# Two-layer decoder with stick-breaking attention, gated linear attention and routed experts

A Trainium2 kernel in Tile, and a series of changes to it. Each change is traced through the code, then its result is given.

Each of two layers runs `mixer`, then `moe`, on 512 tokens of width 1024. In `mixer`, `scores` builds key-by-query logits in a PSUM bank, takes a softplus into `t`, and `weigh` subtracts suffix sums of it with the `nU` and `n1` matmuls before `AF.Exp`; the gated linear attention and the `ada` modulation chains share TensorE, VectorE, ScalarE and GpSimd with it. In `moe`, a router numbers the tokens of 32 experts, GpSimd gathers their rows from `xg`, and sixteen expert pairs pass through `gather`, `hidden`, `down` and the one-hot matmuls of `combine` or `combine_last`. Every tag owns a fixed number of slots or PSUM banks, and a tile that finds none of them free waits at its first write until an earlier tile of its tag is released. Data dependences are tracked by the framework, and `keep_in_program_order`, used by `pm` and `kept_dma`, fixes the relative order of chosen instructions.

## The inputs

The reference program's inputs, by name, type and shape:

~~~text
x: float32 [1, 512, 1024]
c: float32 [1, 1024]
w_ada: float32 [2, 1024, 6144]
b_ada: float32 [2, 6144]
norm_mix: float32 [2, 1024]
norm_ffn: float32 [2, 1024]
w_in: float32 [2, 1024, 3088]
w_gk2: float32 [2, 16, 256]
b_gk: float32 [2, 256]
q_gain: float32 [2, 64]
k_gain: float32 [2, 64]
gla_gain: float32 [2, 128]
w_out: float32 [2, 1024, 1024]
w_router_grp: float32 [2, 1024, 4]
b_router_grp: float32 [2, 4]
w_router_exp: float32 [2, 1024, 32]
b_router_exp: float32 [2, 32]
w_gate: float32 [2, 4, 8, 1024, 256]
w_up: float32 [2, 4, 8, 1024, 256]
w_down: float32 [2, 4, 8, 256, 1024]
~~~

## The kernel

This version passes the check below. Parts that the changes do not touch are left out, as marked.

~~~python
import math
from contextlib import ExitStack
import concourse.bass as bass
import concourse.tile as tile
from concourse import mybir
from concourse.bass import ds
from concourse._compat import with_exitstack
F = mybir.dt.float32
R = mybir.dt.float32r
BF = mybir.dt.bfloat16
I32 = mybir.dt.int32
U32 = mybir.dt.uint32
AF = mybir.ActivationFunctionType
OP = mybir.AluOpType
AX = mybir.AxisListType
PSUM = bass.MemoryType.PSUM
D, S, L = 1024, 512, 2
P = 128
NT, KT = S // P, D // P
EPS = 1e-6
SBW, GKW, GVW, RANK, NIN = 512, 256, 512, 16, 3088
NE, FE, CAP = 32, 256, 64
NX = 16
@with_exitstack
def hybrid_decoder_kernel(ctx, tc, x, c, w_ada, b_ada, norm_mix, norm_ffn, w_in, w_gk2, b_gk, q_gain,
# ... lines 26 to 28 left out
    const = ctx.enter_context(tc.tile_pool(name="const", bufs=1))
    tiny = ctx.enter_context(tc.tile_pool(name="tiny", bufs=2))
    dram = ctx.enter_context(tc.tile_pool(name="dram", bufs=1, space=bass.MemoryType.DRAM))
    V, A, G, T, SY = nc.vector, nc.scalar, nc.gpsimd, nc.tensor, nc.sync
    def slots(pool, tag, bufs, size):
        def get(shape, dt=F, name=None):
            n = 2 if dt == BF else 4
            for d in shape[1:]:
                n *= d
            assert n <= size, (tag, shape)
            return pool.tile(shape, dt, name=name or tag, tag=tag, bufs=bufs)
        return get
    xq = slots(const, "xq", 2, 8192)
    gts = slots(const, "gate_f", 1, 4096)
    small = slots(const, "junk", 1, 1024)
    psum = [None]
    def psum_pool(name):
        if psum[0]:
            psum[0].__exit__(None, None, None)
        psum[:] = [tc.tile_pool(name=name, bufs=1, space=PSUM, reuse_waits="tile")]
        psum.append(psum[0].__enter__())
    def bank(name, tag, bufs, shape=None):
        return psum[1].tile(shape or [P, 512], F, name=name, tag=tag, bufs=bufs)
    def acc(name="acc"):
        return bank(name, "acc", 4)
    def att(name="att"):
        return bank(name, "att", 3)
    def misc(name="misc", shape=None):
        return bank(name, "misc", 1, shape)
    def mm(o, a, b, start, stop):
        T.matmul(o, a, b, start=start, stop=stop, skip_group_check=True)
    def pm(o, a, b, start, stop):
        tc.keep_in_program_order(T.matmul(o, a, b, start=start, stop=stop, skip_group_check=True))
    def keep_warm(b, n):
        ps = bank("warm", "y", 2)
        for _ in range(n):
            pm(ps[:, 0:b.shape[-1]], ident, b, True, True)
    def kept_dma(eng, o, a):
        tc.keep_in_program_order(eng.dma_start(o, a))
    def along(src, offset, n):
        return bass.AP(tensor=src.tensor, offset=src.offset + offset, ap=[[0, P], [1, n]])
    def split(src, hi, lo, eng=V):
        A.activation(hi, src, AF.Copy)
        eng.tensor_tensor(lo, src, hi.bitcast(F), op=OP.subtract)
    def rsqrt(o, a, eps, eng=A):
        V.tensor_scalar(a, a, eps, None, op0=OP.add)
        t = tiny.tile(list(o.shape), F, name="newton")
        if eng is A:
            A.activation(t, a, AF.Ln)
            A.activation(o, t, AF.Exp, scale=-0.5)
        else:
            tc.keep_in_program_order(eng.tensor_tensor(o, a, neg_half[:, 0:o.shape[1]], op=OP.pow))
        V.tensor_tensor(t, o, o, op=OP.mult)
        V.scalar_tensor_tensor(t, t, -0.5, a, op0=OP.mult, op1=OP.mult)
        V.scalar_tensor_tensor(o, t, 1.5, o, op0=OP.add, op1=OP.mult)
    def load_x(src, eng):
        xt = []
        v = src.rearrange("(t p) d -> p t d", p=P)
        for i in range(2):
            t = xq([P, 2, D], name="x")
            eng.dma_start(t, v[:, 2 * i:2 * i + 2])
            xt.append(t)
        return xt
    def dump(name, ap):
        if dbg is not None and name in dbg:
            SY.dma_start(dbg[name], ap)
    ints = gts([P, D], I32, name="ints")
    jp_i = ints[:, 0:128]
    G.iota(jp_i, pattern=[[1, P]], base=0, channel_multiplier=-1)
    jp = ints[:, 512:640].bitcast(F)
    V.tensor_copy(jp, jp_i)
    ident = const.tile([P, P], F, name="ident")
    V.tensor_scalar(ident, jp, 0.0, None, op0=OP.is_equal)
    nU = const.tile([P, P], R, name="nU")
    V.tensor_scalar(nU, jp, 0.0, -1.0, op0=OP.is_le, op1=OP.mult)
    n1 = const.tile([P, P], R, name="n1")
    V.tensor_scalar(n1, jp, 0.0, -1.0, op0=OP.mult, op1=OP.add)
    ident_b, negm_b = const.tile([P, P], BF, name="ident_b"), const.tile([P, 2, P], BF, name="negm_b")
    V.tensor_copy(ident_b, ident)
    for j in range(2):
        V.tensor_scalar(negm_b[:, j], jp, 0.0, -2.0 ** 60, op0=OP.is_le, op1=OP.mult)
    ones = const.tile([P, P], F, name="ones")
    V.memset(ones, 1.0)
    neg_half = const.tile([P, NT], F, name="neg_half")
    V.memset(neg_half, -0.5)
    after_b = const.tile([P, P], BF, name="after_b")
    V.tensor_scalar(after_b, jp, 0.0, None, op0=OP.is_gt)
    ones_b = const.tile([P, P], BF, name="ones_b")
    V.memset(ones_b, 1.0)
    glam = const.tile([P, P], F, name="glam")
    V.tensor_scalar(glam, jp, 0.0, None, op0=OP.is_ge)
    V.memset(glam[0:64, 64:128], 0.0)
    sel = ints[:, 896:1024].bitcast(F)
# ... lines 122 to 126 left out
    iota = const.tile([P, 256], F, name="iota")
    V.tensor_copy(iota, io_i)
    iota16, iota144 = const.tile([P, 8], F, name="iota16"), const.tile([P, NE], F, name="iota144")
# ... lines 130 to 133 left out
    tok = const.tile([P, NT], F, name="tok")
# ... lines 135 to 137 left out
    sid = const.tile([P, NE // 2], F, name="sid")
# ... lines 139 to 141 left out
    thr = const.tile([P, 7], F, name="thr")
    V.tensor_copy(thr, thr_i)
    reset = const.tile([P, 8, 64], BF, name="reset")
    V.memset(reset, 1.0)
    V.memset(reset[:, :, 0:1], 0.0)
    cT = const.tile([P, KT], F, name="cT")
    SY.dma_start(cT, c.rearrange("o (p k) -> p (o k)", k=KT))
    def load_rows():
        rows = rowt[0]([100, P], name="rows")
        for l in range(L):
            for i in range(2):
                r = 32 * l + 16 * i
                kept_dma(SY, rows[r:r + 16], b_ada[l, 3 * D * i:3 * D * i + 2 * D].rearrange("(r p) -> r p", p=P))
        kept_dma(SY, rows[64:80], norm_mix.rearrange("l (k p) -> (l k) p", p=P))
        kept_dma(SY, rows[80:96], norm_ffn.rearrange("l (k p) -> (l k) p", p=P))
        kept_dma(SY, rows[96:100], b_gk.rearrange("l (g p) -> (l g) p", p=P))
        ps = misc("cols")
        T.transpose(ps[:, 0:100], rows, ident[0:100, 0:100])
        V.tensor_copy(cols, ps[:, 0:100])
    def log_exp():
        tc.keep_in_program_order(A.preload_act_table_set("natural_log_exp_and_others"))
    log_exp()
    cs = ints[:, 640:896].bitcast(F).rearrange("p (k m) -> p k m", k=KT)
    ct1 = const.tile([P, KT], F, name="ct1")
    A.activation(ct1, cT, AF.Exp, scale=-1.0)
    A.activation(ct1, ct1, AF.Ln, bias=1.0)
    A.activation(ct1, ct1, AF.Exp, scale=-1.0)
    tc.keep_in_program_order(V.tensor_tensor(ct1, ct1, cT, op=OP.mult))
    V.tensor_copy(cs, ct1[:, :, None].to_broadcast([P, KT, 32]))
    xs = dram.tile([S, D], F, name="xs")
    xg = dram.tile([S, D], F, name="xg")
    mod = [const.tile([P, 6, KT], F, name=f"mod{l}") for l in range(L)]
    gates, gms, rowt = {}, {}, {}
    cols = const.tile([P, 100], F, name="cols")
    bias_r = cols[:, 0:64].rearrange("p (l i k) -> p l i k", l=L, i=4)
    norm_r = cols[:, 64:96].rearrange("p (i l k) -> p i l k", i=2, l=L)
    bgk = cols[:, 96:100]
    halves = {}
    def ada(l, c0, n, raw, bank, at, tails=None):
        vec, half = c0 // D, c0 % D // 512
        src = w_ada[l].rearrange("(p k) n -> p k n", k=KT)
        ws, m = {}, 1024 // n
        for k in range(0, KT, m):
            w = raw([P, m, n], name="wada")
            (kept_dma if tails is None else lambda e, *a: e.dma_start(*a))(SY, w, src[:, k:k + m, c0:c0 + n])
            for i in range(m):
                ws[k + i] = w[:, i]
        yield
        row = rowt[at]([P, n], name="row")
        if tails is None:
            ps = bank("ada")
            for k in range(KT):
                mm(ps[32 * (k % 4):32 * (k % 4) + 32, 0:n], cs[:, k, :], ws[k], k < 4, k >= 4)
            A.copy(row, ps[:, 0:n])
            yield
            ps = bank("adaT")
            for i in range(n // P):
                mm(ps[:, i:i + 1], row[:, P * i:P * i + P], sel[:, 0:1], i == 0, True)
            modulation(l, vec, slice(c0 % D // P, (c0 % D + n) // P), ps)
            yield
            return
        if vec in (2, 5) and not half:
            gates[l, vec] = (gts if vec == 5 else gms[l])([P, D])
            kept_dma(G, gates[l, vec], along(b_ada, l * 6 * D + vec * D, D))
        V.tensor_scalar(row, ws[0], ct1[:, 0:1], None, op0=OP.mult)
        for k in range(1, KT):
            if k % 3 == 0:
                yield
            V.scalar_tensor_tensor(row, ws[k], ct1[:, k:k + 1], row, op0=OP.mult, op1=OP.add)
        yield
        if vec in (2, 5):
            ps = bank("adaT")
            mm(ps, ones, row, True, True)
            g = gates[l, vec][:, 512 * half:512 * half + 512]
            V.tensor_tensor(g, ps, g, op=OP.add)
            yield
        elif half:
            tails.append(tail(l, vec, [halves.pop((l, vec)), row], bank))
        else:
            halves[l, vec] = row
    def modulation(l, vec, k, ps):
        ffn, scale = vec // 3, vec % 3
        m = mod[l][:, 2 * ffn + 1 - scale, k]
        V.tensor_tensor(m, ps[:, 0:k.stop - k.start], bias_r[:, l, 2 * ffn + scale, k], op=OP.add)
        if scale:
            V.scalar_tensor_tensor(m, m, 1.0, norm_r[:, ffn, l, k], op0=OP.add, op1=OP.mult)
            V.tensor_scalar(m, m, math.sqrt(D), None, op0=OP.mult)
    def tail(l, vec, rows, bank):
        ps = bank("sums")
        for h in range(2):
            mm(ps[64 * h:64 * h + 64], ones[:, 0:64], rows[h], True, True)
        A.copy(rows[1], ps)
        v = dram.tile([2, 512], F, name=f"sums{l}{vec}")
        G.dma_start(v, rows[1][0::64])
        yield
        kp = const.tile([KT, P], F, name="kp", tag="kp")
# ... lines 238 to 244 left out
    def square(ss, xt, tt, q):
        junk = small([P, 512], BF, name="junk")
        A.activation(junk, xt[tt // 2][:, tt % 2, 512 * q:512 * q + 512], AF.Square, accum_out=ss[:, q, tt:tt + 1])
    def inv_rms(ss, eng=A):
        rs = tiny.tile([P, NT], F, name="rs")
        sm = tiny.tile([P, NT], F, name="sm")
        V.tensor_tensor(sm, ss[:, 0], ss[:, 1], op=OP.add)
        rsqrt(rs, sm, D * EPS, eng)
        return rs
    def mixer(l, xt, ss, x_src, pool, later):
        kq = slots(pool, "kq", 5, 2048)
        shl = slots(pool, "shl", 7, 2048)
        two_ = slots(pool, "two", 2, 2048)
        ws_ = slots(pool, "ws", 6, 2048)
        hts = slots(pool, "hT", 3, 8192)
        gl = slots(pool, "gl", 6, 2048)
        val = slots(pool, "val", 5, 4096)
        whl = slots(pool, "whl", 6, 2048)
        raw = slots(pool, "raw", 4, 4096)
        s2 = slots(pool, "s2", 4, 2048)
        mixs = slots(pool, "mix", 6, 4096)
        htx = slots(pool, "hX", 1, 8192)
        gms[l] = slots(pool, "gate_m", 1, 4096)
        rowt[l] = slots(pool, "row", 2, 2048)
        for get, n in ((kq, 512), (shl, 512), (two_, 512), (ws_, 512), (hts, 2048), (gl, 512), (val, 1024), (whl, 512),
                       (raw, 1024), (s2, 512), (mixs, 1024), (htx, 2048), (rowt[l], 512)):
            G.memset(get([P, n], name="place")[:, 0:1], 0.0)
        first = {}
        if l == 0:
            for k in range(0, KT, 2):
                first[k] = [ada(l, vec * D + P * k, 256, mixs, misc, l) for vec in (1, 0)]
            xt = [xq([P, 2, D], name="x") for _ in range(2)]
            for tt in range(NT):
                kept_dma(SY, xt[tt // 2][:, tt % 2], x_src[P * tt:P * tt + P, :])
            load_rows()
            for g in first[0]:
                next(g)
        wv = w_in[l].rearrange("(k p) n -> p k n", p=P)
        wo = w_out[l].rearrange("(k p) n -> p k n", p=P)
        gain = const.tile([P, 2], F, name="gain", tag="gain")
# ... lines 285 to 288 left out
        glag = const.tile([P, P], F, name="glag", tag="glag")
        G.dma_start(glag, along(gla_gain, l * P, P))
        wg2 = const.tile([RANK, GKW], F, name="wg2", tag="wg2")
        G.dma_start(wg2, w_gk2[l])
        lrT = const.tile([RANK, S], F, name="lrT", tag="lrT")
# ... lines 294 to 297 left out
        pin = tiny.tile([P, 1], F, name="pin")
# ... lines 299 to 322 left out
        def mixed(i):
            if i // 2 not in mixt:
                if i // 2 == 3:
                    t = htx([P, 2, 2, S], R, name="mixhl")
                    mixt[3] = (t[:, 0], t[:, 1])
                else:
                    mixt[i // 2] = (mixs([P, 2, S], R, name="mixh"), mixs([P, 2, S], R, name="mixl"))
            h, lo = mixt[i // 2]
            return h[:, i % 2], lo[:, i % 2]
# ... lines 332 to 334 left out
        def advance():
            c = chains.pop(0)
            if next(c, "end") != "end":
                chains.append(c)
        def project(cols, n, nb, finish, feature=False, lead=False):
            held, parts, banks = {}, {}, []
            def load(k):
# ... lines 342 to 351 left out
            def prep(k):
                if lead:
                    transposed(k)
                parts[k] = [whl([P, n], R, name="whl") for _ in range(2)]
                split(held.pop(k), *parts[k], G if k % 3 else V)
# ... lines 357 to 376 left out
        def sb_qk(g):
            def finish(banks):
                qk = sbq[g] = xq([P, NT, 8, 64], name="qk")
                so = tiny.tile([P, NT, 8], F, name="sqk")
                ss = tiny.tile([P, NT, 8], F, name="ssq")
# ... lines 382 to 392 left out
        def sb_v(g):
            n = 256 + RANK * g
            def finish(banks):
# ... lines 396 to 399 left out
                if g:
                    lr = tiny.tile([P, NT, RANK], F, name="lr")
# ... lines 402 to 410 left out
        def sb_attend(g):
# ... lines 412 to 414 left out
            def head(hd):
                two = [two_([P, NT, 2, 64]) for _ in range(2)]
                for i in (1, 0):
                    c = 4 * i + hd
                    V.tensor_tensor(two[i], qk[:, :, c:c + 1, :].to_broadcast([P, NT, 2, 64]),
                                    sbr[g][:, :, c:c + 1, None].to_broadcast([P, NT, 2, 64]), op=OP.mult)
                ps = misc("kT")
                for tt in range(NT):
                    T.transpose(ps[:, P * tt:P * tt + P], two[1][:, tt].rearrange("p a d -> p (a d)"), ident)
                ks = kq([P, S], R, name="ks")
                A.activation(ks, ps, AF.Copy, scale=gain[:, 1:2])
                V.scalar_tensor_tensor(ks[64:128], ps[64:128], gain[64:128, 1:2], ks[64:128].bitcast(F),
                                       op0=OP.mult, op1=OP.subtract)
                ps = att("qT")
                for tt in range(NT):
                    T.transpose(ps[:, P * tt:P * tt + P], two[0][:, tt].rearrange("p a d -> p (a d)"), ident)
                qh = kq([P, S], R, name="qh")
                ql = kq([P, S], R, name="ql")
# ... lines 433 to 436 left out
            def scores(hd, u):
                ks, qh, ql, sums, wts = kept[hd]
                blocks, c0 = units[u]
                w = slice(c0, 512)
                nb = len(blocks)
                z = att("z")
                n = 0
                for j, a, b, q0 in blocks:
                    for m in (qh, ql):
                        mm(z[:, a:b], ks[:, P * j:P * j + P], m[:, q0:q0 + b - a], n == 0, False)
                        n += 1
                mm(z[:, c0:c0 + P * nb], ident_b, negm_b[:, 0:nb].rearrange("p n q -> p (n q)"), False, False)
                t = s2([P, 512], name="t")
                A.activation(t[:, w], z[:, w], AF.Abs)
                A.activation(t[:, w], t[:, w], AF.Exp, scale=-1.0)
                A.activation(t[:, w], t[:, w], AF.Ln, bias=1.0)
                V.scalar_tensor_tensor(t[:, w], z[:, w], 0.0, t[:, w], op0=OP.max, op1=OP.add)
                sh = shl([P, 512], R, name="sh")
                sl = shl([P, 512], R, name="sl")
                if u == 0:
                    G.memset(sh[:, 0:P].bitcast(F), 0.0)
                    G.memset(sl[:, 0:P].bitcast(F), 0.0)
                split(t[:, w], sh[:, w], sl[:, w])
                sums.append((sh, sl))
                return z
            def weigh(hd, u, z):
                ks, qh, ql, sums, wts = kept[hd]
                blocks, c0 = units[u]
                w = slice(c0, 512)
                for i in range(2):
                    s = [q[i] for q in sums]
                    if u == 0:
                        mm(z[:, 0:256], nU, s[0][:, 0:256], False, False)
                        mm(z[:, 256:512], nU, s[0][:, 256:512], False, False)
                    else:
                        mm(z[:, w], nU, s[u][:, w], False, False)
                        if u == 2:
                            mm(z[:, 128:512], n1, s[1][:, 128:512], False, False)
                        mm(z[:, 256:512], n1, s[0][:, 256:512], False, False)
                    mm(z[:, 256:512], n1, s[0][:, 0:256], False, i == 1)
                wt = ws_([P, 512], name="w")
                A.activation(wt[:, w], z[:, w], AF.Exp)
                wts.append(wt)
            seg = [(0, 2, 0, 0), (1, 1, 128, 128), (2, 0, 256, 256), (3, 0, 384, 128)]
            def values(pr):
                v = sbv[g]
                po = misc("pv")
                for n, (j, u, q0, c0) in enumerate(seg):
                    for i in range(2):
                        hd = 2 * pr + i
                        mm(po[64 * i:64 * i + 64, q0:512], v[:, j, 64 * hd:64 * hd + 64],
                           kept[hd][4][u][:, c0:c0 + 512 - q0], n == 0, n == 3)
                split(po, *mixed(2 * g + pr))
                done.add(2 * g + pr)
# ... lines 491 to 509 left out
        def gla_gates(g, q, k):
# ... lines 511 to 524 left out
            dec = tiny.tile([P, 8], F, name="dec")
# ... lines 526 to 537 left out
        def gla_qk(g):
            def finish(banks):
                q = gl([P, S], name="gq")
                k = gl([P, S], name="gk")
                A.copy(q, banks[0])
                V.tensor_copy(k, banks[1])
                chains.append(gla_gates(g, q, k))
            project([(3 * SBW + P * g, P), (3 * SBW + GKW + P * g, P)], 256, 2, finish, feature=True)
        def gla_vr(g):
            def finish(banks):
                gv = val([P, NT, 2, P], name="gv")
                gr = val([P, NT, 2, P], name="gr")
                for tt in range(NT):
                    A.copy(gv[:, tt].rearrange("p h d -> p (h d)"), banks[tt][:, 0:256])
                    V.tensor_copy(gr[:, tt].rearrange("p h d -> p (h d)"), banks[tt][:, 256:512])
                gvr[g] = (gv, gr)
                chains.append(gla_attend(g))
            project([(3 * SBW + 2 * GKW + 256 * g, 256), (3 * SBW + 2 * GKW + GVW + 256 * g, 256)], 512, NT, finish)
        def gla_attend(g):
# ... lines 557 to 602 left out
            for h in range(2):
# ... lines 604 to 613 left out
                so, ss = tiny.tile([P, NT], F, name="oso"), tiny.tile([P, NT], F, name="oss")
# ... lines 615 to 631 left out
            def load(n):
                if n % 2 == 0:
                    t = raw([P, 2, 512], name="raw")
                    SY.dma_start(t, wo[:, ks[n]:ks[n] + 2, cols])
                    held[n], held[n + 1], held[n, "raw"] = t[:, 0], t[:, 1], t
            def prep(n):
                if not xr:
                    xr.extend(load_x(x_src, G))
                if n % 2 == 0:
                    t = held[n, "raw"]
                    G.tensor_tensor(t, t, gates[l, 2][:, None, cols].to_broadcast([P, 2, 512]), op=OP.mult)
                parts[n] = (whl([P, 512], R, name="wh"), whl([P, 512], R, name="wl"))
                split(held.pop(n), *parts[n], G if n % 2 else V)
            def product(n, tt):
                mh, ml = mixed(ks[n])
                wh, wl = parts[n]
                t = slice(P * tt, P * tt + P)
                for j, (a, m) in enumerate(((mh[:, t], wh), (mh[:, t], wl), (ml[:, t], wh))):
                    mm(banks[tt], a, m, n == 0 and j == 0, n == len(ks) - 1 and j == 2)
            def add(tt):
                xc = xr[tt // 2][:, tt % 2, cols]
                V.tensor_tensor(xc, banks[tt], xc, op=OP.add)
                if ks[-1] == KT - 1:
                    square(ss, xr, tt, cch)
# ... lines 656 to 691 left out
        ss = tiny.tile([P, 2, NT], F, name="ss")
# ... lines 693 to 715 left out
    def router_weights(l, s2):
        for i in (2, 3):
            v = dram.tile([D], F, name=f"mod{l}{i}")
            G.dma_start(v.rearrange("(k p) -> p k", p=P), mod[l][:, i])
            G.dma_start(mod[l][:, i + 2], v.rearrange("(p k) -> p k", k=KT))
        wr = const.tile([P, KT, 36], F, name="wr", tag="wr")
        kept_dma(G, wr[:, :, 0:4], w_router_grp[l].rearrange("(k p) n -> p k n", p=P))
        kept_dma(G, wr[:, :, 4:36], w_router_exp[l].rearrange("(k p) n -> p k n", p=P))
        lc = const.tile([P, 36], F, name="lc", tag="lc")
# ... lines 725 to 735 left out
    def logits(l, xt, ks, s2):
# ... lines 737 to 739 left out
        for k in ks:
            ps = att("xT")
            for tt in range(NT):
                T.transpose(ps[:, P * tt:P * tt + P], xt[tt // 2][:, tt % 2, P * k:P * k + P], ident)
            t = s2([P, S], name="xT")
            (A.copy if k % 2 else V.tensor_copy)(t, ps)
            for tt in range(NT):
                mm(lg[:, tt], t[:, P * tt:P * tt + P], wr[:, k], tt == 0 and k == 0, k == KT - 1)
    def logits_of(l, xt, tt, s2):
        wr, lc, lg = route[l]
        ps = att("xT")
        for k in range(4, KT):
            T.transpose(ps[:, P * (k - 4):P * (k - 3)], xt[tt // 2][:, tt % 2, P * k:P * k + P], ident)
        t = s2([P, S], name="xT")
        (A.copy if tt % 2 else V.tensor_copy)(t, ps)
        for k in range(4, KT):
            mm(lg[:, tt], t[:, P * (k - 4):P * (k - 3)], wr[:, k], False, k == KT - 1)
    def moe(l, xt, ss, pool):
        wgu = slots(pool, "wgu", 5, 16384)
        wd = slots(pool, "wd", 4, 8192)
        g4 = slots(pool, "gT", 3, 4096)
        rows_ = slots(pool, "rows", 4, 4096)
        ot = slots(pool, "o", 2, 2048)
        ohl = slots(pool, "ohl", 4, 2048)
        ohs = slots(pool, "ohT", 1, 2048)
        s2 = slots(pool, "s2", 2, 2048)
        s1 = slots(pool, "s1", 4, 1024)
        queue = [(0, 0), (0, 1), (0, 2), (0, 3), (1, 0), (1, 1), (0, 4), (1, 2), (1, 3)]
        for i in range(0, NE, 2):
            queue += [(0, e) for e in (i + 5, i + 6) if e < NE] + [(1, e) for e in (i + 4, i + 5) if e < NE]
        loaded = {}
        def load_expert(which, src):
            if which:
                t = wd([P, 2048], name="wd")
                SY.dma_start(t, src(w_down).rearrange("(p k) n -> p (k n)", p=P))
            else:
                t = wgu([P, 2, 2048], name="wgu")
                for h, w in enumerate((w_gate, w_up)):
                    SY.dma_start(t[:, h], src(w).rearrange("(p k) n -> p (k n)", p=P))
            return t
        def load_weights(n):
            for _ in range(min(n, len(queue))):
                w, e = queue.pop(0)
                loaded[w, e] = load_expert(w, lambda src: src[l, e // 8, e % 8])
        load_weights(9)
        wr, lc, lg = route.pop(l)
        rs = inv_rms(ss)
        for tt in range(NT):
            xn = rows_([P, KT, P], name="xn")
            A.activation(xn, xt[tt // 2][:, tt % 2].rearrange("t (p k) -> t k p", k=KT), AF.Copy, scale=rs[:, tt:tt + 1])
            kept_dma(G, xg[P * tt:P * tt + P, :], xn.rearrange("t k p -> t (k p)"))
        def t3(n, name, dt=F):
            return pool.tile([P, NT, n], dt, name=name)
        def b3(ap, n):
            return ap.to_broadcast([P, NT, n])
        def ib(n, src=iota):
            return src[:, None, 0:n].to_broadcast([P, NT, n])
        lo = t3(36, "lo")
        for tt in range(NT):
            V.scalar_tensor_tensor(lo[:, tt], lg[:, tt], rs[:, tt:tt + 1], lc, op0=OP.mult, op1=OP.add)
        dump(f"lo{l}", lo)
        psum_pool(f"psum_moe{l}")
        def first_max(v, n, name):
            m, d, oh, ix = t3(1, name + "m"), t3(n, name + "d"), t3(n, name + "oh"), t3(1, name + "ix")
            V.reduce_max(m, v, axis=AX.X)
            V.tensor_tensor(d, v, b3(m, n), op=OP.subtract)
            V.scalar_tensor_tensor(oh, d, 0.0, ib(n, iota16), op0=OP.is_ge, op1=OP.mult)
            V.tensor_reduce(ix, oh, axis=AX.X, op=OP.min)
            if name != "b":
                V.tensor_tensor(oh, ib(n, iota16), b3(ix, n), op=OP.is_equal)
            return m, d, ix, oh
        _, ge, gi, go = first_max(lo[:, :, 0:4], 4, "g")
        pick = pool.tile([P, NT, 8, 4], F, name="pick")
        V.tensor_tensor(pick, lo[:, :, 4:36].rearrange("p t (g e) -> p t e g", g=4),
                        go[:, :, None, :].to_broadcast([P, NT, 8, 4]), op=OP.mult)
        sl = t3(8, "sl")
        V.reduce_sum(sl, pick, axis=AX.X)
# ... lines 817 to 821 left out
        ex = pool.tile([P, NT, 2, NE], F, name="ex")
        for k, ix in ((0, i1), (1, i2)):
            V.scalar_tensor_tensor(eid[:, :, k:k + 1], gi, 8.0, ix, op0=OP.mult, op1=OP.add)
            V.tensor_tensor(ex[:, :, k], ib(NE, iota144), b3(eid[:, :, k:k + 1], NE), op=OP.is_equal)
        both = t3(NE, "both", BF)
        V.tensor_tensor(both, ex[:, :, 0], ex[:, :, 1], op=OP.add)
        exn = ohl([P, NT * 2, NE], name="exn")
        V.tensor_tensor(exn.rearrange("p (t k) e -> p t (k e)", k=2), ex.rearrange("p t k e -> p t (k e)"),
                        tok[:, :, None].to_broadcast([P, NT, 2 * NE]), op=OP.mult)
        keep_warm(lo.rearrange("p t e -> p (t e)"), 10)
        rk = misc("rk", [P, NT + 1, NE])
        for tt in range(NT + 1):
            for t2 in range(min(tt + 1, NT)):
                pm(rk[:, tt], after_b if t2 == tt else ones_b, both[:, t2], tt == 0, t2 == min(tt, NT - 1))
        keep_warm(lo.rearrange("p t e -> p (t e)"), 6)
        pos = t3(2, "pos")
        tmp = pool.tile([P, NT, 2, NE], F, name="tmp")
        n_e = pool.tile([P, NE], F, name="n_e")
        V.tensor_tensor(tmp, ex, rk[:, 0:NT, None, :].to_broadcast([P, NT, 2, NE]), op=OP.mult)
        V.reduce_sum(pos, tmp, axis=AX.X)
        slot, far = t3(2, "slot"), t3(2, "far")
# ... lines 843 to 848 left out
        def numbered(ps, idx):
            none = tiny.tile(list(idx.shape), F, name="none")
            V.tensor_scalar(none, ps, 0.0, 65536.0, op0=OP.is_equal, op1=OP.mult)
            V.scalar_tensor_tensor(idx, ps, -1.0, none, op0=OP.add, op1=OP.add)
        def fetch(idx):
            r = rows_([P, D], name="rows")
            G.indirect_dma_start(r, None, xg[:, :], bass.IndirectOffsetOnAxis(ap=idx, axis=0),
                                 bounds_check=S - 1, oob_is_err=False)
            return r
        def gather(fetched):
            n = P * len(fetched)
            gT = []
            def make():
                for k2 in range(KT // 2):
                    if k2 % 2 == 0:
                        gT.append(g4([P, 4, n], name="gT"))
                    ps = bank("g", "g", 2)
                    for k in (2 * k2, 2 * k2 + 1):
                        if k % 2:
                            yield
                        for j, r in enumerate(fetched):
                            at = n * (k % 2) + P * j
                            tc.keep_in_program_order(T.transpose(ps[:, at:at + P], r[:, P * k:P * k + P], ident))
                    for k in (2 * k2, 2 * k2 + 1):
                        src = ps[:, n * (k % 2):n * (k % 2) + n]
                        m, b = mod[l][:, 4, k:k + 1], mod[l][:, 5, k:k + 1]
                        o = gT[k // 4][:, k % 4]
                        if k % 2:
                            A.activation(o, src, AF.Identity, scale=m, bias=b)
                        else:
                            V.tensor_scalar(o, src, m, b, op0=OP.mult, op1=OP.add)
                    yield
            return gT, make()
        def hidden(gT, c0, ws):
            n = len(ws)
            gu = bank("gu", "gu", 1)
# ... lines 885 to 897 left out
        def turn(hs):
            ps = misc("hsT")
            for j in range(2):
                tc.keep_in_program_order(T.transpose(ps[:, P * j:P * j + P], hs[:, j::2], ident))
            hT = s1([P, 2, P], name="hT")
            A.copy(hT, ps[:, 0:256].rearrange("p (j s) -> p j s", j=2))
            return hT
        def down(hT, ws, i=None):
# ... lines 906 to 910 left out
            for q in range(2):
# ... lines 912 to 921 left out
                else:
# ... lines 923 to 925 left out
                    else:
                        hi, lo = ohl([P, 512], R, name="ohi"), ohl([P, 512], R, name="olo")
                    A.activation(hi, o, AF.Copy)
                    (G if last is None else V).tensor_tensor(lo, o, hi.bitcast(F), op=OP.subtract)
                    parts.append((hi, lo))
            return parts
        def add(tt, q, ps, last):
            xc = xt[tt // 2][:, tt % 2, 512 * q:512 * q + 512]
            V.tensor_tensor(xc, ps, xc, op=OP.add)
            if last:
                if l < L - 1:
                    square(ss, xt, tt, q)
                else:
                    SY.dma_start(out[0, P * tt:P * tt + P, 512 * q:512 * q + 512], xc)
        def places(i):
            o1 = s2([P, S], name="o1")
            V.tensor_scalar(o1, slots_row[:, 0], sid[:, i:i + 1], None, op0=OP.is_equal)
            oT = (rows_ if i == NE // 2 - 1 else ohs)([P, S], R, name="oT")
            V.scalar_tensor_tensor(oT, slots_row[:, 1], sid[:, i:i + 1], o1, op0=OP.is_equal, op1=OP.add)
            return oT
        units = [(tt, q) for tt in range(NT) for q in range(2)]
        def combine(u, oT, parts):
            tt, q = units[u]
            ps = bank("y", "y", 2)
            for j in range(2):
                pm(ps, oT[:, P * tt:P * tt + P], parts[q][j], j == 0, j == 1)
            add(tt, q, ps, False)
        def combine_last(pairs):
            order = [units[u] for u in (0, 2, 4, 6, 1, 3, 5, 7)]
            tags = [("y", 2), ("y", 2), ("g", 2), ("g", 2), ("gu", 1), ("misc", 1), ("d", 2), ("d", 2)]
            ps = {}
            def unit(n, u):
                tt, q = order[u]
                if n == 0:
                    ps[u] = bank("y", *tags[u])
                oT, parts = pairs[n]
                for j in range(2):
                    pm(ps[u], oT[:, P * tt:P * tt + P], parts[q][j], n == 0 and j == 0, n == 1 and j == 1)
                if n:
                    add(tt, q, ps[u], True)
# ... lines 966 to 970 left out
        def spread(slot, slot0):
            sb = tiny.tile([P, NT, 2], F, name="sb")
# ... lines 973 to 985 left out
        def add_rows(wT, o, n):
            for tt in range(NT):
                for q in range(2):
                    ps = bank("y", "y", 2)
                    mm(ps, wT[0:n, P * tt:P * tt + P], o[q][0:n], True, True)
                    add(tt, q, ps, True)
        over, xcnt = t3(2, "over"), pool.tile([P, 1], I32, name="xcnt")
        xei, xslot = pool.tile([P, NX + 1], I32, name="xei"), pool.tile([P, 1], F, name="xslot")
        def overflow_lists():
            cmp = s2([P, NE, 7], name="cmp")
            V.tensor_tensor(cmp, n_e[:, :, None].to_broadcast([P, NE, 7]), thr[:, None, :].to_broadcast([P, NE, 7]), op=OP.is_gt)
            extra = pool.tile([P, NE], F, name="extra")
            V.reduce_sum(extra, cmp, axis=AX.X)
            upto = pool.tile([P, NE], F, name="upto")
            V.tensor_tensor_scan(upto, ones[:, 0:NE], extra, 0.0, op0=OP.mult, op1=OP.add)
            base = pool.tile([P, NE], F, name="base")
            V.tensor_tensor(base, upto, extra, op=OP.subtract)
            cq = pool.tile([P, NT, 2, 7], F, name="cq")
            V.tensor_tensor(cq, pos[:, :, :, None].to_broadcast([P, NT, 2, 7]),
                            thr[:, None, None, :].to_broadcast([P, NT, 2, 7]), op=OP.is_ge)
            q = t3(2, "q")
            V.reduce_sum(q, cq, axis=AX.X)
            xb = s2([P, NT, 2, NE], name="xb")
            V.tensor_tensor(xb, ex, base[:, None, None, :].to_broadcast([P, NT, 2, NE]), op=OP.mult)
            V.reduce_sum(over, xb, axis=AX.X)
            V.scalar_tensor_tensor(over, over, float(CAP), pos, op0=OP.mult, op1=OP.add)
            V.tensor_scalar(over, over, 1.0 - CAP, None, op0=OP.add)
            V.tensor_scalar(q, q, 0.0, None, op0=OP.is_gt)
            V.tensor_tensor(over, over, q, op=OP.mult)
            V.tensor_scalar(over, over, -1.0, None, op0=OP.add)
            V.tensor_copy(xcnt, upto[:, NE - 1:NE])
            ge_ = s2([P, NX, NE], name="ge_")
            V.tensor_tensor(ge_, iota[:, 0:NX, None].to_broadcast([P, NX, NE]),
                            upto[:, None, :].to_broadcast([P, NX, NE]), op=OP.is_ge)
            xe = pool.tile([P, NX + 1], F, name="xe")
            V.memset(xe, 0.0)
            V.reduce_sum(xe[:, 0:NX], ge_, axis=AX.X)
            V.tensor_scalar(xe, xe, float(NE - 1), None, op0=OP.min)
            V.tensor_copy(xei, xe)
            V.memset(xslot, 0.0)
        ohp = [ohl([P, NT, 2, CAP], name="ohp") for _ in range(2)]
        for h in range(2):
            places_h = pos.rearrange("p t k -> p (t k)")[:, NT * h:NT * h + NT, None, None]
            tc.keep_in_program_order(V.tensor_tensor(ohp[h], iota[:, None, None, 0:CAP].to_broadcast([P, NT, 2, CAP]),
                                                     places_h.to_broadcast([P, NT, 2, CAP]), op=OP.is_equal))
        def by_slot(values, name):
            lst = misc(name, [P, NE])
            for i in range(NT * 2):
                pm(lst, ohp[i // NT][:, i % NT].rearrange("p a s -> p (a s)"), values[:, i], i == 0, i == NT * 2 - 1)
            return lst.rearrange("p (i a) -> p i a", a=2)
        idx = pool.tile([P, NE // 2], I32, name="idx")
        nv = by_slot(exn, "nv")
        for a in range(2):
            numbered(nv[64 * a:64 * a + 64, :, a], idx[64 * a:64 * a + 64])
        keep_warm(lo.rearrange("p t e -> p (t e)"), 14)
        fetched = [fetch(idx[:, i:i + 1]) for i in range(4)]
        gs = t3(1, "gs")
        A.activation(ge, ge, AF.Exp)
# ... lines 1044 to 1049 left out
        A.activation(e2, e2, AF.Exp)
        tc.keep_in_program_order(A.preload_act_table_set("silu_and_others"))
        den = t3(1, "den")
        V.tensor_scalar(den, e2, 1.0, None, op0=OP.add)
# ... lines 1054 to 1058 left out
        exw = tmp.rearrange("p t k e -> p (t k) e")
        V.tensor_tensor(exw, ex.rearrange("p t k e -> p (t k) e"), cw.rearrange("p t k -> p (t k)")[:, :, None].to_broadcast([P, NT * 2, NE]), op=OP.mult)
        cws = pool.tile([P, NE // 2], F, name="cws")
        slots_row = pool.tile([P, 2, S], F, name="slots_row")
        def weights_by_slot():
            lv = by_slot(exw, "lst")
            V.tensor_copy(cws[0:64], lv[0:64, :, 0])
            V.tensor_copy(cws[64:128], lv[64:128, :, 1])
            for k in range(2):
                ps = bank("slots", "y", 2)
                dg = ot([P, NT, P], name="dg")
                V.tensor_tensor(dg, ident[:, None, :].to_broadcast([P, NT, P]),
                                slot[:, :, k:k + 1].to_broadcast([P, NT, P]), op=OP.mult)
                for tt in range(NT):
                    pm(ps[:, P * tt:P * tt + P], n1.bitcast(F), dg[:, tt], tt == 0, True)
                A.copy(slots_row[:, k], ps)
        gT, rest = gather(fetched[0:2])
        for _ in rest:
            pass
        hs = None
        for i in range(NE // 2):
            while not {(0, 2 * i), (0, 2 * i + 1)} <= set(loaded):
                load_weights(1)
            if i % 2 == 0:
                now = gT
                if i < NE // 2 - 2:
                    gT, rest = gather(fetched[i + 2:i + 4])
                    fetched += [fetch(idx[:, j:j + 1]) for j in range(i + 4, min(i + 6, NE // 2))]
            if i:
                part = places(i - 1), down(hT, [loaded.pop((1, e)) for e in (2 * i - 2, 2 * i - 1)], i - 1)
            *_, hs = hidden(now, P * (i % 2), [loaded.pop((0, e)) for e in (2 * i, 2 * i + 1)])
            load_weights(4)
            if i == 1:
                overflow_lists()
            if i == NE // 2 - 1:
                break
            if i == 0:
                weights_by_slot()
            for u in range(4):
                for v in range(2):
                    if i:
# ... lines 1100 to 1110 left out
        with tc.For_i(0, n_x, 1):
            ei = nc.values_load(xei[0:1, 0:1], engines=[mybir.EngineType.SP], min_val=0, max_val=NE - 1)
            def one(src):
                return src[l].rearrange("g e a b -> (g e) a b")[ds(ei, 1)].rearrange("e a b -> (e a) b")
            wx = [load_expert(w, one) for w in range(2)]
            nx = misc("nx", [P, 1])
            sb = tiny.tile([P, NT, 2], F, name="sb")
# ... lines 1118 to 1124 left out
            ix = tiny.tile([P, 1], I32, name="ix")
# ... lines 1126 to 1132 left out
            sh1 = tiny.tile([P, NX], I32, name="sh1")
# ... lines 1134 to 1138 left out
    xt, ss = None, tiny.tile([P, 2, NT], F, name="ss")
    for l in range(L):
        if l:
            psum_pool(f"psum_mixer{l}")
        with tc.tile_pool(name=f"mixer{l}", bufs=1, reuse_waits="tile") as pool:
            raw = slots(pool, "raw", 4, 4096)
            def later(s2, l=l, raw=raw):
                tails, left = [], 2
                for ll, j in [(l, j) for j in range(4, 12)] + [(l + 1, j) for j in range(4) if l + 1 < L]:
                    for _ in ada(ll, 512 * j, 512, raw, misc, l, tails):
                        yield
                        if tails and next(tails[0], "end") == "end":
                            tails.pop(0)
                            left -= 1
                            if left == 0:
                                router_weights(l, s2)
                for t in tails:
                    yield from t
            xt, ss = mixer(l, xt, ss, x[0] if l == 0 else xs[:, :], pool, later)
            dump(f"mix{l}", xt[0])
        if stop == f"mixer{l}":
            return
        with tc.tile_pool(name=f"moe{l}", bufs=1, reuse_waits="tile") as pool:
# ... lines 1162 to 1165 left out
_INS = ['x', 'c', 'w_ada', 'b_ada', 'norm_mix', 'norm_ffn', 'w_in', 'w_gk2', 'b_gk', 'q_gain', 'k_gain', 'gla_gain',
        'w_out', 'w_router_grp', 'b_router_grp', 'w_router_exp', 'b_router_exp', 'w_gate', 'w_up', 'w_down']
_OUTS = [((1, S, D), 'float32')]
def kernel(**inputs):
# ... lines 1170 to 1176 left out
    for name in _INS:
        a = _np.ascontiguousarray(inputs[name])
        arrays[f"in_{name}_dram"] = a
        args.append(nc.dram_tensor(f"in_{name}_dram", a.shape, _mybir.dt.from_np(a.dtype), kind="ExternalInput").ap())
    for i, (shape, dtype) in enumerate(_OUTS):
        dt = _mybir.dt.from_np(_np.dtype(dtype))
        args.append(nc.dram_tensor(f"out_{i}_dram", shape, dt, kind="ExternalOutput").ap())
# ... lines 1184 to 1188 left out
~~~

## The check

Each version is built for the chip and then run in the instruction-level simulator with its race detector on. The run must end, and the outputs must be finite and agree with the reference within bounds. A version can fail by a data race (a PSUM bank conflict among them), a semaphore race, a deadlock, NaN or inf, wrong values, a read of memory that it has not written, or a refusal by the build. The simulator fills memory that was never written with NaN and refuses most reads of bytes that still belong to an earlier tile. Tile gives a tile its slot at its first write; tiles of one tag take their slots in the order in which the code first writes them, while other ready work may be reordered; a deadlock over slots is found when the kernel is built.

## Change 1, to the kernel above

~~~diff
--- before.py
+++ after.py
@@ -103,16 +103,16 @@
     V.tensor_scalar(nU, jp, 0.0, -1.0, op0=OP.is_le, op1=OP.mult)
     n1 = const.tile([P, P], R, name="n1")
     V.tensor_scalar(n1, jp, 0.0, -1.0, op0=OP.mult, op1=OP.add)
-    ident_b, negm_b = const.tile([P, P], BF, name="ident_b"), const.tile([P, 2, P], BF, name="negm_b")
-    V.tensor_copy(ident_b, ident)
-    for j in range(2):
-        V.tensor_scalar(negm_b[:, j], jp, 0.0, -2.0 ** 60, op0=OP.is_le, op1=OP.mult)
+    after = const.tile([P, P], F, name="after")
+    V.tensor_scalar(after, jp, 0.0, None, op0=OP.is_gt)
+    negm = const.tile([P, P], F, name="negm")
+    V.tensor_scalar(negm, jp, 0.0, -30000.0, op0=OP.is_le, op1=OP.mult)
     ones = const.tile([P, P], F, name="ones")
     V.memset(ones, 1.0)
     neg_half = const.tile([P, NT], F, name="neg_half")
     V.memset(neg_half, -0.5)
     after_b = const.tile([P, P], BF, name="after_b")
-    V.tensor_scalar(after_b, jp, 0.0, None, op0=OP.is_gt)
+    V.tensor_copy(after_b, after)
     ones_b = const.tile([P, P], BF, name="ones_b")
     V.memset(ones_b, 1.0)
     glam = const.tile([P, P], F, name="glam")
@@ -425,7 +425,7 @@
                 A.activation(ks, ps, AF.Copy, scale=gain[:, 1:2])
                 V.scalar_tensor_tensor(ks[64:128], ps[64:128], gain[64:128, 1:2], ks[64:128].bitcast(F),
                                        op0=OP.mult, op1=OP.subtract)
-                ps = att("qT")
+                ps = misc("qT")
                 for tt in range(NT):
                     T.transpose(ps[:, P * tt:P * tt + P], two[0][:, tt].rearrange("p a d -> p (a d)"), ident)
                 qh = kq([P, S], R, name="qh")
@@ -437,20 +437,21 @@
             def scores(hd, u):
                 ks, qh, ql, sums, wts = kept[hd]
                 blocks, c0 = units[u]
-                w = slice(c0, 512)
-                nb = len(blocks)
                 z = att("z")
                 n = 0
                 for j, a, b, q0 in blocks:
                     for m in (qh, ql):
                         mm(z[:, a:b], ks[:, P * j:P * j + P], m[:, q0:q0 + b - a], n == 0, False)
                         n += 1
-                mm(z[:, c0:c0 + P * nb], ident_b, negm_b[:, 0:nb].rearrange("p n q -> p (n q)"), False, False)
+                w = slice(c0, 512)
+                nb = len(blocks)
                 t = s2([P, 512], name="t")
                 A.activation(t[:, w], z[:, w], AF.Abs)
                 A.activation(t[:, w], t[:, w], AF.Exp, scale=-1.0)
                 A.activation(t[:, w], t[:, w], AF.Ln, bias=1.0)
                 V.scalar_tensor_tensor(t[:, w], z[:, w], 0.0, t[:, w], op0=OP.max, op1=OP.add)
+                tv = t[:, c0:c0 + P * nb].rearrange("p (n q) -> p n q", n=nb)
+                V.tensor_tensor(tv, tv, after[:, None, :].to_broadcast([P, nb, P]), op=OP.mult)
                 sh = shl([P, 512], R, name="sh")
                 sl = shl([P, 512], R, name="sl")
                 if u == 0:
@@ -463,6 +464,7 @@
                 ks, qh, ql, sums, wts = kept[hd]
                 blocks, c0 = units[u]
                 w = slice(c0, 512)
+                nb = len(blocks)
                 for i in range(2):
                     s = [q[i] for q in sums]
                     if u == 0:
@@ -474,6 +476,8 @@
                             mm(z[:, 128:512], n1, s[1][:, 128:512], False, False)
                         mm(z[:, 256:512], n1, s[0][:, 256:512], False, False)
                     mm(z[:, 256:512], n1, s[0][:, 0:256], False, i == 1)
+                zv = z[:, c0:c0 + P * nb].rearrange("p (n q) -> p n q", n=nb)
+                V.scalar_tensor_tensor(zv, zv, 0.0, negm[:, None, :].to_broadcast([P, nb, P]), op0=OP.min, op1=OP.add)
                 wt = ws_([P, 512], name="w")
                 A.activation(wt[:, w], z[:, w], AF.Exp)
                 wts.append(wt)
~~~

The change drops the `ident_b` by `negm_b` masking matmul from `scores`, masks with `after` on `t` and `negm` on `z` using VectorE instead, and moves the `qT` bank from `att` to `misc`. Two things are to be checked: whether the two masks cover every diagonal block and give the sums and weights zeros there, and whether the single `misc` bank is free of `kT` when `qT` is written.

`jp` is column minus partition, so `jp <= 0` marks a query at or before the key; there `after` is 0 and `negm` is -30000. `seg` places key block 0 at column 0 of unit 2, block 1 at 128 of unit 1, and blocks 2 and 3 at 256 and 128 of unit 0. The range `c0:c0 + P * nb` is then 0:128, 128:256 and 128:384, which holds all four diagonal blocks.

The product with `after` precedes `split(t[:, w], sh[:, w], sl[:, w])`, so masked entries add zero to the sums. An allowed entry of `z` has lost at least its own softplus and is at most 0 up to rounding, so the `min` keeps it. A masked entry ends at or below -30000, and `AF.Exp` gives 0.

`misc` has one bank. `kT` has two readers, the `A.activation` into `ks` and the `V.scalar_tensor_tensor` into `ks[64:128]`, both written before `misc("qT")`. They need `kT`, `gain` and `ks`, and nothing from `qT`. The bank is released, and the first `qT` transpose waits for that release.

Verdict: it passes the check.

Result: the version passed the check.

## Change 2, on top of change 1

~~~diff
--- before.py
+++ after.py
@@ -41,6 +41,7 @@
     xq = slots(const, "xq", 2, 8192)
     gts = slots(const, "gate_f", 1, 4096)
     small = slots(const, "junk", 1, 1024)
+    rowt = slots(const, "row", 2, 2048)
     psum = [None]
     def psum_pool(name):
         if psum[0]:
@@ -146,8 +147,8 @@
     V.memset(reset[:, :, 0:1], 0.0)
     cT = const.tile([P, KT], F, name="cT")
     SY.dma_start(cT, c.rearrange("o (p k) -> p (o k)", k=KT))
+    rows = rowt([100, P], name="rows")
     def load_rows():
-        rows = rowt[0]([100, P], name="rows")
         for l in range(L):
             for i in range(2):
                 r = 32 * l + 16 * i
@@ -171,13 +172,13 @@
     xs = dram.tile([S, D], F, name="xs")
     xg = dram.tile([S, D], F, name="xg")
     mod = [const.tile([P, 6, KT], F, name=f"mod{l}") for l in range(L)]
-    gates, gms, rowt = {}, {}, {}
+    gates, gms = {}, {}
     cols = const.tile([P, 100], F, name="cols")
     bias_r = cols[:, 0:64].rearrange("p (l i k) -> p l i k", l=L, i=4)
     norm_r = cols[:, 64:96].rearrange("p (i l k) -> p i l k", i=2, l=L)
     bgk = cols[:, 96:100]
     halves = {}
-    def ada(l, c0, n, raw, bank, at, tails=None):
+    def ada(l, c0, n, raw, bank, tails=None):
         vec, half = c0 // D, c0 % D // 512
         src = w_ada[l].rearrange("(p k) n -> p k n", k=KT)
         ws, m = {}, 1024 // n
@@ -187,7 +188,7 @@
             for i in range(m):
                 ws[k + i] = w[:, i]
         yield
-        row = rowt[at]([P, n], name="row")
+        row = rowt([P, n], name="row")
         if tails is None:
             ps = bank("ada")
             for k in range(KT):
@@ -265,14 +266,13 @@
         mixs = slots(pool, "mix", 6, 4096)
         htx = slots(pool, "hX", 1, 8192)
         gms[l] = slots(pool, "gate_m", 1, 4096)
-        rowt[l] = slots(pool, "row", 2, 2048)
         for get, n in ((kq, 512), (shl, 512), (two_, 512), (ws_, 512), (hts, 2048), (gl, 512), (val, 1024), (whl, 512),
-                       (raw, 1024), (s2, 512), (mixs, 1024), (htx, 2048), (rowt[l], 512)):
+                       (raw, 1024), (s2, 512), (mixs, 1024), (htx, 2048)):
             G.memset(get([P, n], name="place")[:, 0:1], 0.0)
         first = {}
         if l == 0:
             for k in range(0, KT, 2):
-                first[k] = [ada(l, vec * D + P * k, 256, mixs, misc, l) for vec in (1, 0)]
+                first[k] = [ada(l, vec * D + P * k, 256, mixs, misc) for vec in (1, 0)]
             xt = [xq([P, 2, D], name="x") for _ in range(2)]
             for tt in range(NT):
                 kept_dma(SY, xt[tt // 2][:, tt % 2], x_src[P * tt:P * tt + P, :])
@@ -759,18 +759,18 @@
         for k in range(4, KT):
             mm(lg[:, tt], t[:, P * (k - 4):P * (k - 3)], wr[:, k], False, k == KT - 1)
     def moe(l, xt, ss, pool):
-        wgu = slots(pool, "wgu", 5, 16384)
+        wgu = slots(pool, "wgu", 4, 16384)
         wd = slots(pool, "wd", 4, 8192)
-        g4 = slots(pool, "gT", 3, 4096)
+        g4 = slots(pool, "gT", 4, 4096)
         rows_ = slots(pool, "rows", 4, 4096)
         ot = slots(pool, "o", 2, 2048)
         ohl = slots(pool, "ohl", 4, 2048)
-        ohs = slots(pool, "ohT", 1, 2048)
+        ohs = slots(pool, "ohT", 2, 2048)
         s2 = slots(pool, "s2", 2, 2048)
         s1 = slots(pool, "s1", 4, 1024)
-        queue = [(0, 0), (0, 1), (0, 2), (0, 3), (1, 0), (1, 1), (0, 4), (1, 2), (1, 3)]
-        for i in range(0, NE, 2):
-            queue += [(0, e) for e in (i + 5, i + 6) if e < NE] + [(1, e) for e in (i + 4, i + 5) if e < NE]
+        queue = [(0, 0), (0, 1), (0, 2), (0, 3), (1, 0), (1, 1), (1, 2), (1, 3)]
+        for i in range(4, NE, 2):
+            queue += [(0, i), (0, i + 1), (1, i), (1, i + 1)]
         loaded = {}
         def load_expert(which, src):
             if which:
@@ -785,13 +785,13 @@
             for _ in range(min(n, len(queue))):
                 w, e = queue.pop(0)
                 loaded[w, e] = load_expert(w, lambda src: src[l, e // 8, e % 8])
-        load_weights(9)
+        load_weights(8)
         wr, lc, lg = route.pop(l)
         rs = inv_rms(ss)
         for tt in range(NT):
             xn = rows_([P, KT, P], name="xn")
             A.activation(xn, xt[tt // 2][:, tt % 2].rearrange("t (p k) -> t k p", k=KT), AF.Copy, scale=rs[:, tt:tt + 1])
-            kept_dma(G, xg[P * tt:P * tt + P, :], xn.rearrange("t k p -> t (k p)"))
+            kept_dma(A, xg[P * tt:P * tt + P, :], xn.rearrange("t k p -> t (k p)"))
         def t3(n, name, dt=F):
             return pool.tile([P, NT, n], dt, name=name)
         def b3(ap, n):
@@ -1076,6 +1076,7 @@
                 for tt in range(NT):
                     pm(ps[:, P * tt:P * tt + P], n1.bitcast(F), dg[:, tt], tt == 0, True)
                 A.copy(slots_row[:, k], ps)
+        weights_by_slot()
         gT, rest = gather(fetched[0:2])
         for _ in rest:
             pass
@@ -1096,8 +1097,6 @@
                 overflow_lists()
             if i == NE // 2 - 1:
                 break
-            if i == 0:
-                weights_by_slot()
             for u in range(4):
                 for v in range(2):
                     if i:
@@ -1149,7 +1148,7 @@
             def later(s2, l=l, raw=raw):
                 tails, left = [], 2
                 for ll, j in [(l, j) for j in range(4, 12)] + [(l + 1, j) for j in range(4) if l + 1 < L]:
-                    for _ in ada(ll, 512 * j, 512, raw, misc, l, tails):
+                    for _ in ada(ll, 512 * j, 512, raw, misc, tails):
                         yield
                         if tails and next(tails[0], "end") == "end":
                             tails.pop(0)
~~~

The change moves `rowt` into `const`, resizes `wgu`, `gT` and `ohT`, reorders the weight `queue`, stores `xg` from the ScalarE queue, and calls `weights_by_slot` before the first `gather`. Two things are to be checked: whether each load in the new `queue` order gets its `wgu` or `wd` slot without waiting on work behind it, and whether each `row` tile keeps its slot until its last read.

The first eight entries fill the four `wgu` and four `wd` slots with experts 0 to 3. After `hidden` in trip i, `load_weights(4)` takes `(0, 2i+4)`, `(0, 2i+5)`, `(1, 2i+4)` and `(1, 2i+5)`. The `wgu` pair replaces experts 2i and 2i+1, whose reader is that `hidden`. The `wd` pair replaces the same experts, whose reader is `down` in trip i+1. Both readers use weights loaded earlier in the queue, so no load waits on one behind it.

`row` has two slots, now in `const`, which outlives both mixers. `rows` is read by one transpose, a row of `first` by two `mm` calls after one `yield`, with as many slots and the same order of requests as before the move, and a gate row by one matmul. A shift or scale vector keeps its first half in `halves` and its second in the other slot. `later` calls `next(tails[0], "end")` after the next `ada` has reached its first `yield`, which stands above `row = rowt([P, n], name="row")`. By then `tail` has written both matmuls, the copy and the store, so every reader precedes the next request.

`weights_by_slot` reads `exw`, `ohp` and `slot`, all written above its new call.

Verdict: it passes the check.

Result: the version passed the check.

## Change 3, on top of change 2

~~~diff
--- before.py
+++ after.py
@@ -791,7 +791,7 @@
         for tt in range(NT):
             xn = rows_([P, KT, P], name="xn")
             A.activation(xn, xt[tt // 2][:, tt % 2].rearrange("t (p k) -> t k p", k=KT), AF.Copy, scale=rs[:, tt:tt + 1])
-            kept_dma(A, xg[P * tt:P * tt + P, :], xn.rearrange("t k p -> t (k p)"))
+            kept_dma(G, xg[P * tt:P * tt + P, :], xn.rearrange("t k p -> t (k p)"))
         def t3(n, name, dt=F):
             return pool.tile([P, NT, n], dt, name=name)
         def b3(ap, n):
@@ -829,7 +829,7 @@
             V.tensor_tensor(ex[:, :, k], ib(NE, iota144), b3(eid[:, :, k:k + 1], NE), op=OP.is_equal)
         both = t3(NE, "both", BF)
         V.tensor_tensor(both, ex[:, :, 0], ex[:, :, 1], op=OP.add)
-        exn = ohl([P, NT * 2, NE], name="exn")
+        exn = pool.tile([P, NT * 2, NE], F, name="exn")
         V.tensor_tensor(exn.rearrange("p (t k) e -> p t (k e)", k=2), ex.rearrange("p t k e -> p t (k e)"),
                         tok[:, :, None].to_broadcast([P, NT, 2 * NE]), op=OP.mult)
         keep_warm(lo.rearrange("p t e -> p (t e)"), 10)
@@ -944,7 +944,7 @@
         def places(i):
             o1 = s2([P, S], name="o1")
             V.tensor_scalar(o1, slots_row[:, 0], sid[:, i:i + 1], None, op0=OP.is_equal)
-            oT = (rows_ if i == NE // 2 - 1 else ohs)([P, S], R, name="oT")
+            oT = ohs([P, S], R, name="oT")
             V.scalar_tensor_tensor(oT, slots_row[:, 1], sid[:, i:i + 1], o1, op0=OP.is_equal, op1=OP.add)
             return oT
         units = [(tt, q) for tt in range(NT) for q in range(2)]
@@ -1076,7 +1076,6 @@
                 for tt in range(NT):
                     pm(ps[:, P * tt:P * tt + P], n1.bitcast(F), dg[:, tt], tt == 0, True)
                 A.copy(slots_row[:, k], ps)
-        weights_by_slot()
         gT, rest = gather(fetched[0:2])
         for _ in rest:
             pass
@@ -1097,6 +1096,8 @@
                 overflow_lists()
             if i == NE // 2 - 1:
                 break
+            if i == 0:
+                weights_by_slot()
             for u in range(4):
                 for v in range(2):
                     if i:
~~~

The change issues the `xg` stores from GpSimd, gives `exn` its own tile, takes every `oT` from `ohs`, and returns `weights_by_slot` to iteration 0 of the expert loop. Two things are to be checked: whether the two `ohT` slots hold both `oT` tiles that `combine_last` reads, and whether `cws` and `slots_row` are written before their first readers in the loop.

`combine_last` reads `pairs[0]` and `pairs[1]`, each with one `oT`, so two tiles of tag `ohT` are live together, and the tag has two slots. There are `NE // 2`, or 16, pairs, and pairs 14 and 15 take the slots of pairs 12 and 13. Those are read by `pm(ps, oT[:, P * tt:P * tt + P], parts[q][j], j == 0, j == 1)` in `combine`, which opens and closes its bank within one pair and so needs no later `oT`. Both slots come free, and pair 15 does not wait for pair 14.

`weights_by_slot` is now written in trip 0, after `hidden` and `load_weights(4)`. `places`, the reader of `slots_row`, is called under `if i:`, so its first call is in trip 1; `down`, the one stage of `hidden`, `turn` and `down` that receives the pair index, is called there too. `exw`, `ohp` and `slot` are complete above the loop, and `overflow_lists` first runs in trip 1 and writes none of them.

Writers therefore precede readers in the traced order, and the tracked dependence makes the reads wait.

Verdict: it passes the check.

Result: the version passed the check.

## Change 4, on top of change 2

~~~diff
--- before.py
+++ after.py
@@ -765,12 +765,12 @@
         rows_ = slots(pool, "rows", 4, 4096)
         ot = slots(pool, "o", 2, 2048)
         ohl = slots(pool, "ohl", 4, 2048)
-        ohs = slots(pool, "ohT", 2, 2048)
+        ohs = slots(pool, "ohT", 1, 2048)
         s2 = slots(pool, "s2", 2, 2048)
         s1 = slots(pool, "s1", 4, 1024)
-        queue = [(0, 0), (0, 1), (0, 2), (0, 3), (1, 0), (1, 1), (1, 2), (1, 3)]
-        for i in range(4, NE, 2):
-            queue += [(0, i), (0, i + 1), (1, i), (1, i + 1)]
+        queue = [(0, 0), (0, 1), (0, 2), (0, 3), (1, 0), (1, 1), (0, 4), (1, 2), (1, 3)]
+        for i in range(0, NE, 2):
+            queue += [(0, e) for e in (i + 5, i + 6) if e < NE] + [(1, e) for e in (i + 4, i + 5) if e < NE]
         loaded = {}
         def load_expert(which, src):
             if which:
@@ -785,13 +785,13 @@
             for _ in range(min(n, len(queue))):
                 w, e = queue.pop(0)
                 loaded[w, e] = load_expert(w, lambda src: src[l, e // 8, e % 8])
-        load_weights(8)
+        load_weights(9)
         wr, lc, lg = route.pop(l)
         rs = inv_rms(ss)
         for tt in range(NT):
             xn = rows_([P, KT, P], name="xn")
             A.activation(xn, xt[tt // 2][:, tt % 2].rearrange("t (p k) -> t k p", k=KT), AF.Copy, scale=rs[:, tt:tt + 1])
-            kept_dma(A, xg[P * tt:P * tt + P, :], xn.rearrange("t k p -> t (k p)"))
+            kept_dma(G, xg[P * tt:P * tt + P, :], xn.rearrange("t k p -> t (k p)"))
         def t3(n, name, dt=F):
             return pool.tile([P, NT, n], dt, name=name)
         def b3(ap, n):
~~~

The change sets `ohT` to one slot, restores the interleaved weight `queue` with nine initial loads while `wgu` keeps four slots, and issues the `xg` stores from GpSimd. Two things are to be checked: whether the load of `(0, 4)` can wait for a `wgu` slot without holding back anything that slot's release needs, and whether each `oT` is fully read before `places` writes the next into `ohT`.

`(0, 0)` to `(0, 3)` fill the four `wgu` slots, so `(0, 4)` waits until `hidden` of trip 0 has read `(0, 0)`. That call needs `(0, 0)`, `(0, 1)` and rows fetched from `xg` through GpSimd. Behind `(0, 4)` stand `(1, 2)` and `(1, 3)`, which `down` first reads in trip 2.

Trip i then asks for `(0, 2i+5)`, `(0, 2i+6)`, `(1, 2i+4)` and `(1, 2i+5)`. The furthest wait is that of `(0, 2i+6)`, for `hidden` of trip i+1 to read `(0, 2i+2)`. That trip uses `(0, 2i+2)`, `(0, 2i+3)`, `(1, 2i)` and `(1, 2i+1)`, all earlier in the queue, so no wait closes on itself.

`part` is rebound in every trip after the first, and `combine` starts and stops its bank with one pair, `j == 0, j == 1`. A read of one `oT` never needs the next, so pairs 0 to 14 follow each other through the single `ohT` slot. `combine_last` needs pair 15 beside pair 14; for `i == NE // 2 - 1` that tile comes from `rows_`, whose four 4,096-byte slots hold its 2,048 bytes. It asks nothing of `ohT`.

Verdict: it passes the check.

Result: the version passed the check.

## Change 5, on top of change 2

~~~diff
--- before.py
+++ after.py
@@ -829,7 +829,7 @@
             V.tensor_tensor(ex[:, :, k], ib(NE, iota144), b3(eid[:, :, k:k + 1], NE), op=OP.is_equal)
         both = t3(NE, "both", BF)
         V.tensor_tensor(both, ex[:, :, 0], ex[:, :, 1], op=OP.add)
-        exn = ohl([P, NT * 2, NE], name="exn")
+        exn = pool.tile([P, NT * 2, NE], F, name="exn")
         V.tensor_tensor(exn.rearrange("p (t k) e -> p t (k e)", k=2), ex.rearrange("p t k e -> p t (k e)"),
                         tok[:, :, None].to_broadcast([P, NT, 2 * NE]), op=OP.mult)
         keep_warm(lo.rearrange("p t e -> p (t e)"), 10)
@@ -944,7 +944,7 @@
         def places(i):
             o1 = s2([P, S], name="o1")
             V.tensor_scalar(o1, slots_row[:, 0], sid[:, i:i + 1], None, op0=OP.is_equal)
-            oT = (rows_ if i == NE // 2 - 1 else ohs)([P, S], R, name="oT")
+            oT = ohs([P, S], R, name="oT")
             V.scalar_tensor_tensor(oT, slots_row[:, 1], sid[:, i:i + 1], o1, op0=OP.is_equal, op1=OP.add)
             return oT
         units = [(tt, q) for tt in range(NT) for q in range(2)]
@@ -1041,7 +1041,6 @@
         nv = by_slot(exn, "nv")
         for a in range(2):
             numbered(nv[64 * a:64 * a + 64, :, a], idx[64 * a:64 * a + 64])
-        keep_warm(lo.rearrange("p t e -> p (t e)"), 14)
         fetched = [fetch(idx[:, i:i + 1]) for i in range(4)]
         gs = t3(1, "gs")
         A.activation(ge, ge, AF.Exp)
~~~

The change gives `exn` its own tile in `pool`, takes every `oT` from `ohs`, and removes the fourteen `keep_warm` matmuls before the first `fetch` calls. Two things are to be checked: whether the two `ohT` slots keep both `oT` tiles intact until `combine_last` has read them, and whether no later instruction depends on the removed write to the `y` bank.

`places` writes one `oT` per expert pair, sixteen in all, and the version it starts from gives `ohT` two slots. In `combine` the matmuls of a pair open with `j == 0` and close with `j == 1`, so reading one `oT` requires no later one. Pairs 14 and 15 thus inherit the slots of pairs 12 and 13 once those are read. Any later tile of the tag would have to wait for their readers, so both stay in place for `combine_last`. `exn` now owns 1,024 bytes per partition and is read by `by_slot(exn, "nv")` as before its move.

`keep_warm` takes `bank("warm", "y", 2)`, writes 144 columns of it, and its `ps` is a local name that it never reads. Later `y` tiles are `slots`, whose four 128-column matmuls start with `tt == 0`, and those of `combine`, `combine_last` and `add_rows`, whose first matmul covers all 512 columns with start set. The Trainium skill's page "PSUM — Partial Sum Buffer" states that such a first matmul clears the written bits of the whole 2 KiB bank. Nothing is inherited from the removed write, and the values are unchanged.

Verdict: it passes the check.

Result: the version passed the check.

## Change 6, to the kernel above

~~~diff
--- before.py
+++ after.py
@@ -59,6 +59,8 @@
         T.matmul(o, a, b, start=start, stop=stop, skip_group_check=True)
     def pm(o, a, b, start, stop):
         tc.keep_in_program_order(T.matmul(o, a, b, start=start, stop=stop, skip_group_check=True))
+    def tp(o, a, b):
+        tc.keep_in_program_order(T.transpose(o, a, b))
     def keep_warm(b, n):
         ps = bank("warm", "y", 2)
         for _ in range(n):
@@ -211,7 +213,7 @@
         yield
         if vec in (2, 5):
             ps = bank("adaT")
-            mm(ps, ones, row, True, True)
+            pm(ps, ones, row, True, True)
             g = gates[l, vec][:, 512 * half:512 * half + 512]
             V.tensor_tensor(g, ps, g, op=OP.add)
             yield
~~~

The change adds a helper `tp`, which nothing shown calls, and issues the gate matmul in `ada` through `pm`, so that it keeps its program order. Two things are to be checked: whether the ordered matmul can always get its `misc` bank without waiting on an instruction ordered after it, and whether `row` and `ones` are complete when it reads them.

`later` passes `misc` as `bank`, and `misc` has one bank. The printed holders of it around this matmul are `kT`, `pv`, `cols`, `ada`, `sums` and `adaT`. Each is filled and then read by lines that follow with no `yield` between, so the reads that free the bank are traced before the next holder's first write. Here too `V.tensor_tensor(g, ps, g, op=OP.add)` directly follows the matmul.

`keep_in_program_order` only adds order in the direction in which the code is written. First writes of the `misc` tiles also follow the code. Both kinds of edge point forward, and the reads that the matmul waits for lie behind it, so neither kind of edge makes one of them need an instruction ordered after it.

`row` is written by `V.tensor_scalar` for k = 0 and by seven `V.scalar_tensor_tensor` steps, k = 1 to 7, all above the matmul; the tracked dependence on the last one holds for `pm` as for any matmul. `ones` is a `const` tile set once by `V.memset(ones, 1.0)`. `pm` passes the same operands and flags, so `g` gets the same sum.

Verdict: it passes the check.

Result: the version passed the check.

## Change 7, to the kernel above

~~~diff
--- before.py
+++ after.py
@@ -445,7 +445,8 @@
                     for m in (qh, ql):
                         mm(z[:, a:b], ks[:, P * j:P * j + P], m[:, q0:q0 + b - a], n == 0, False)
                         n += 1
-                mm(z[:, c0:c0 + P * nb], ident_b, negm_b[:, 0:nb].rearrange("p n q -> p (n q)"), False, False)
+                w = slice(c0, 512)
+                nb = len(blocks)
                 t = s2([P, 512], name="t")
                 A.activation(t[:, w], z[:, w], AF.Abs)
                 A.activation(t[:, w], t[:, w], AF.Exp, scale=-1.0)
~~~

The change removes the `ident_b` by `negm_b` matmul from `scores` and assigns `w` and `nb` a second time in its place. Two things are to be checked: whether the masked entries of the diagonal blocks still add zero to the sums taken from `t`, and whether those entries of `z` still give zero weights after the `AF.Exp` in `weigh`.

The removed matmul added -2^60 wherever `jp <= 0`, that is for a query at or before the key: 8,256 of the 16,384 entries in each diagonal block. There `AF.Abs` gave 2^60, `AF.Exp` of its negative gave 0, `AF.Ln` of 1 gave 0 and `max` with 0 gave 0, so `t` was 0. Now `z` holds the bare product, and `t` is ln(1 + e^z), above zero. `nU` subtracts from key m the terms of all keys p >= m, so an allowed entry also loses the terms of keys at or after its query. `n1` takes whole blocks from earlier keys in the same way.

In `weigh` the only additions to `z` are these sums, and `A.activation(wt[:, w], z[:, w], AF.Exp)` follows. Query 0 has all 128 keys of block 0 masked, and only segment `(0, 2, 0, 0)` reaches its column of `po`, which should be zero. Key 127 now gets the weight e^(z - t), which is above zero, so `values` mixes in later tokens.

Assigning `w` and `nb` again changes nothing. Every number stays finite, and the attention and `out` disagree with the reference.

Verdict: it gives wrong values.

Result: the version gave wrong values.

~~~text
output 0 (1, 512, 1024): relative error 5.124e-01 (under 2e-2 is asked for); farthest at (0, 2, 350): 29.094804763793945 for -12.30103874206543
~~~
